# A change to a kernel

A Trainium2 kernel in raw Bass. Each change is traced through the code before it is run; then its result is given, and at the end why.

## The inputs

From the reference program:

~~~python
D_MODEL = 1024
BATCH = 1
SEQ = 256
DEPTH = 2
CTX_LEN = 256
GRID_W = 64
CHUNK = 128
BRANCH_W = 512
N_BRANCH = 3
N_HEADS_RWKV = 8
HEAD_DIM_RWKV = BRANCH_W // N_HEADS_RWKV
DECAY_LORA = 64
AAA_LORA = 64
MV_LORA = 32
GATE_LORA = 128
N_HEADS_RET = 4
HEAD_DIM_RET = BRANCH_W // N_HEADS_RET
N_HEADS_HGRN = 4
HEAD_DIM_HGRN = BRANCH_W // N_HEADS_HGRN
D_FF = 4 * D_MODEL
ROPE_BASE = 10000.0
NORM_EPS = 1e-6
RWKV_LN_EPS = 64e-5
L2_EPS = 1e-12
RWKV_SIZES = (BRANCH_W, BRANCH_W, BRANCH_W, DECAY_LORA, DECAY_LORA, AAA_LORA, AAA_LORA, GATE_LORA)
N_RWKV_IN = 3 * BRANCH_W + 2 * DECAY_LORA + 2 * AAA_LORA + GATE_LORA
N_RET_IN = 4 * BRANCH_W
N_HGRN_IN = 5 * BRANCH_W
N_GATE_IN = N_BRANCH * D_MODEL
N_IN = N_RWKV_IN + N_RET_IN + N_HGRN_IN + N_GATE_IN
kernel_name = 'hybrid_rwkv7_retnet_hgrn2_prefix_dit'
~~~

The reference program's inputs, by name, type and shape:

~~~text
x: float32 [1, 256, 1024]
c: float32 [1, 1024]
ctx: float32 [1, 256, 1024]
c_ctx: float32 [1024]
ada_w: float32 [2, 1024, 6144]
ada_b: float32 [2, 6144]
norm1_w: float32 [2, 1024]
norm2_w: float32 [2, 1024]
w_in: float32 [2, 1024, 9600]
rwkv_mu: float32 [2, 1920]
rwkv_w0: float32 [2, 2, 512]
rwkv_w_up: float32 [2, 2, 64, 512]
rwkv_a0: float32 [2, 2, 512]
rwkv_a_up: float32 [2, 2, 64, 512]
rwkv_g_up: float32 [2, 128, 512]
rwkv_k_k: float32 [2, 512]
rwkv_k_a: float32 [2, 512]
rwkv_r_k: float32 [2, 512]
rwkv_lnx_w: float32 [2, 512]
rwkv_lnx_b: float32 [2, 512]
rwkv_v0: float32 [1, 512]
rwkv_v_down: float32 [1, 1024, 32]
rwkv_v_up: float32 [1, 32, 512]
ret_decay: float32 [2, 2, 4]
hgrn_lb: float32 [2, 2, 512]
hgrn_norm_w: float32 [2, 512]
w_branch: float32 [2, 3, 512, 1024]
w_out: float32 [2, 1024, 1024]
mlp_w1: float32 [2, 1024, 4096]
mlp_w2: float32 [2, 4096, 1024]
final_norm_w: float32 [1024]
~~~

## The kernel

This version passes the check below. Parts that the changes do not touch are left out, as marked.

~~~python
import numpy as np
import concourse.bass as bass
import concourse.mybir as mybir
from contextlib import ExitStack
F32 = mybir.dt.float32
F32R = mybir.dt.float32r
U32 = mybir.dt.uint32
ALU = mybir.AluOpType
ACT = mybir.ActivationFunctionType
P = 128
D = 1024
KT = D // P
N = 512
NC = 256
L = 2
BW = 512
NT = BW // P
C = 64
M = N // C
FF = 4 * D
GRID = 64
# ... lines 22 to 28 stand in the diff
K_STRICT, K_INCL, K_LEV = 512, 640, 768
K_HLEV = 1152
# ... lines 31 to 37 left out
PARTS = dict(mu=15, w0=8, a0=8, kk=4, ka=4, rk=4, lnw=4, lnb=4, v0=4, lb=8, hnw=4, n1=8, n2=8, adab=48, dec=8)
# ... lines 39 to 51 left out
RT_A = 11264
RT_CS, RT_LAG, RT_STRIP = 10240, 14336, 16640
RT_QK, RT_V, RT_O, RT_ROT = 19712, 21760, 23808, 25344
RW_D = [4096, 11776]
RW_SCR, RW_KK, RW_SQ, RW_KS, RW_VT = 19456, 21504, 22016, 22528, 23040
RW_RKV, RW_SMALL, RW_W, RW_VD = 23552, 25088, 26624, 28928
(KR, BT, KTI, LT, TT, ABT, MT, AKT, RR, YK, BTT, KTT, WW) = (
    0, 1024, 1536, 2048, 2560, 3072, 3584, 4096, 4608, 5120, 6144, 6656, 7168)
HG_F, HG_Q, HG_K, HG_A, HG_V, HG_T = 6144, 10240, 14336, 18432, 24576, 26624
# ... lines 61 to 75 stand in the diff
    out += [("ret", l, c, j) for c in range(NT) for j in range(3)]
    out += [("small", l, j) for j in range(3 if l == 0 else 4)]
    out += [("rw", l, c, j) for c in range(NT) for j in (1, 0, 2)]
    out += [("hf", l, h, j) for h in range(4) for j in range(4)]
    return out + [("hi", l, q) for q in range(4)]
def split_order(l):
    out = mixer_order(l)
    for f in range(KT):
        out += [("ga", l, f, b) for b in range(3)] + [("br", l, f, 0), ("br", l, f, 2)]
# ... lines 85 to 88 left out
def schedule_slots():
    out = []
    def ada(*place):
        for what in ADA_AT.get(place, ()):
            if what is not None:
                out.extend(("ada", *what, q) for q in range(4))
    for l in range(L):
        ada("start", l)
        for key in split_order(l):
            out.append(key)
            if key[0] == "ret" and key[3] == 1:
                ada("rk", l, key[2])
# ... lines 101 to 108 stand in the diff
        self.sem, self.name, self.log, self.known, self.n = ctx.enter_context(nc.semaphore(name)), name, log, known, 0
    def step(self, key=None, by=1):
        self.n += by
        if key is not None:
            self.also(key)
        return by
    def also(self, key):
        assert key not in self.log, key
        self.log[key] = (self.name, self.n)
    def at(self, *key):
        if self.known is None:
            return 1
        name, n = self.known[key]
        assert name == self.name, (key, name, self.name)
        return n
# ... lines 124 to 126 left out
        self.loaded, self.held, self.where, self.before = loaded, held, {}, []
# ... lines 128 to 130 left out
        self.before = sorted({self.held[i] for i in range(b, b + self.width) if i in self.held}, key=str)
# ... lines 132 to 136 left out
        drained = [self.known[("drained", *key)] for key in self.before]
# ... lines 138 to 141 left out
def build_program(nc, known, wts, wsm, vec, con, rcon, xin, xscr, vscr, out):
    log = {}
    with ExitStack() as ctx:
        place = {}
        def sb(name, shape, dt=F32):
            t = ctx.enter_context(nc.sbuf_tensor(name, shape, dt))
            place[name] = nc.sbuf_base - 4 * int(np.prod(shape[1:]))
            return t
        ring = sb("weight_ring", [P, RING, SLOT])
        high = sb("weights_high", [P, HIGHS, SLOT], F32R)
        hT = sb("normed", [P, KT, N])
        normed_hi = sb("normed_high", [P, KT, N], F32R)
        vfirst = sb("v_first", [P, NT, N])
# ... lines 155 to 162 stand in the diff
        ring_r = same_place("weight_ring", "weight_ring_parts", [P, RING, SLOT])
        hT_r = same_place("normed", "normed_low_part", [P, KT, N])
# ... lines 165 to 178 left out
        mid_filled, out_filled = counter("mid_filled"), counter("out_filled")
        vec_cond, act_cond = counter("vec_cond"), counter("act_cond")
        vec_norm, act_norm = counter("vec_norm"), counter("act_norm")
        vec_ret, act_ret, pool_ret = counter("vec_ret"), counter("act_ret"), counter("pool_ret")
        vec_rwkv, act_rwkv, pool_rwkv = counter("vec_rwkv"), counter("act_rwkv"), counter("pool_rwkv")
# ... lines 184 to 186 left out
        weights = [counter(f"weights_{i}") for i in range(RING)]
        loaded_vectors, loaded_x = counter("loaded_vectors"), counter("loaded_x")
        loaded_constants = counter("loaded_constants")
        loaded_ret_constants, loaded_small_weights = counter("loaded_ret_constants"), counter("loaded_small_weights")
# ... lines 191 to 206 left out
        split_at = {key: i for i, key in enumerate(splits)}
        def wk(off, n=N):
            return work[:, off:off + n]
# ... lines 210 to 226 left out
        def by_blocks(at, other, b, n, within=1):
# ... lines 228 to 230 left out
        def live(l):
            return [(0, 0, NC), (1, NC, N)] if l < L - 1 else [(1, NC, N)]
# ... lines 233 to 238 stand in the diff
        def ada_steps(rows, what):
            if what is None:
# ... lines 241 to 243 left out
        ret_order = [("P", 0), ("R", 0), ("P", 1), ("A", 0), ("R", 1), ("O", 0), ("P", 2), ("A", 1), ("N", 0), ("R", 2),
                     ("O", 1), ("P", 3), ("A", 2), ("N", 1), ("R", 3), ("O", 2), ("A", 3), ("N", 2), ("O", 3), ("N", 3)]
# ... lines 246 to 255 left out
        def _(eng):
            mm = nc.tensor.matmul
            def slot(*key):
                i = slot_at[key]
                eng.wait_ge(weights[i % RING].sem, 16 * (i // RING + 1))
                return ring[:, i % RING, :]
            def split(*key):
                i, n = slot_at[key], split_at[key]
                eng.wait_ge(vec_split.sem, vec_split.at("weights split", n))
# ... lines 265 to 304 left out
            def tile_sum(rhs, key, n):
# ... lines 306 to 308 left out
                mm(ps[:, 0:n], ones, rhs, start=True, stop=True).then_inc(dense_filled.sem, dense_filled.step(key))
# ... lines 310 to 323 left out
            def norm(l, which):
# ... lines 325 to 331 left out
                mm(ps[:, 0:t1 - t0], ones, work[:, TN + 2560:TN + 2560 + t1 - t0], start=True, stop=True).then_inc(
                    out_filled.sem, out_filled.step(("squares summed", l, which)))
            rows = []
            def modulation(*place):
                for what in ADA_AT.get(place, ()):
                    finished = ada_steps(rows, what)
                    if what is not None:
# ... lines 339 to 350 stand in the diff
                        ps = outb.fill("ada columns", *before)
                        for free in outb.freed():
                            eng.wait_ge(*free)
                        for j in range(4):
                            last = mm(ps[:, 2 * j:2 * j + 2], wk(ROWS2 + P * j, P), kcol(K_SEL, 2), start=True, stop=True)
                        last.then_inc(out_filled.sem, out_filled.step(("ada columns", *before)))
            eng.wait_ge(loaded_vectors.sem, loaded_vectors.at("vectors"))
            eng.wait_ge(act_cond.sem, act_cond.at("cond silu"))
            for l in range(L):
                lo, w, m0 = first_query(l)
                modulation("start", l)
                if l == 0:
                    norm(l, 1)
                for q in range(4):
                    tokens_out("rv", split("rv", l, q), l, q, range(4), True)
                for what, c in ret_order:
                    qk = RT_QK + 1024 * (c % 2)
                    A = RT_A + 1536 * (c % 2)
# ... lines 369 to 373 left out
                    if what == "A":
                        eng.wait_ge(vec_ret.sem, vec_ret.at("roped", l, c))
# ... lines 376 to 394 left out
                        eng.wait_ge(vec_ret.sem, vec_ret.at("drained", "rA", l, c, 2))
                        eng.wait_ge(act_ret.sem, act_ret.at("drained", "rv tile", l, 3))
# ... lines 397 to 431 left out
                        eng.wait_ge(act_rwkv.sem, act_rwkv.at("drained", "small", l, 3))
# ... lines 433 to 480 left out
                        eng.wait_ge(act_rwkv.sem, act_rwkv.at("drained", "vT", l, c))
# ... lines 482 to 490 left out
                                eng.wait_ge(vec_rwkv.sem, vec_rwkv.at("drained", "l1", l, c, d))
                            else:
                                eng.wait_ge(vec_rwkv.sem, vec_rwkv.at("drained", "dT", l, c, d, j - 1))
# ... lines 494 to 499 left out
                            eng.wait_ge(act_rwkv.sem, act_rwkv.at("drained", "Z", l, c, d, j))
                            if j > 1:
                                eng.wait_ge(vec_rwkv.sem, vec_rwkv.at("drained", "dR", l, c, d, j - 1))
# ... lines 503 to 515 left out
                        eng.wait_ge(vec_rwkv.sem, vec_rwkv.at("drained", "dR", l, c, d, 5))
# ... lines 517 to 522 left out
                        eng.wait_ge(act_rwkv.sem, act_rwkv.at("drained", "uk", l, c, d))
# ... lines 524 to 541 left out
                                    eng.wait_ge(vec_rwkv.sem, vec_rwkv.at("S", l, c, d, i))
                                if i == 1:
                                    eng.wait_ge(vec_rwkv.sem, vec_rwkv.at("drained", "pt", l, c, d))
# ... lines 545 to 559 left out
                                eng.wait_ge(vec_rwkv.sem, vec_rwkv.at("S", l, c, d, i))
# ... lines 561 to 564 left out
                                eng.wait_ge(vec_rwkv.sem, vec_rwkv.at("drained", "rr", l, c, d))
# ... lines 566 to 577 left out
                                last.then_inc(out_filled.sem, out_filled.step(("O", l, c, d)))
# ... lines 579 to 625 left out
                def hout(h):
                    eng.wait_ge(act_hgrn.sem, act_hgrn.at("drained", "hl", l, h, 7))
                    eng.wait_ge(act_hgrn.sem, act_hgrn.at("drained", "hl", l, h, 8))
                    if h == 0:
                        eng.wait_ge(act_hgrn.sem, act_hgrn.at("drained", "hi tile", l, 3))
# ... lines 631 to 633 left out
                    A = HG_A + 1536 * h
# ... lines 635 to 653 left out
                for h in range(4):
# ... lines 655 to 658 left out
                    mm(ps[:, 0:w], ones, wk(HG_T + 512 + 512 * (h % 2))[:, lo:N], start=True, stop=True).then_inc(
                        mid_filled.sem, mid_filled.step(("hN", l, h)))
                t0, t1 = rspan(l)
                eng.wait_ge(act_hgrn.sem, act_hgrn.at("drained", "hf", l, 3, 3))
                for f in range(KT):
                    for b in range(3):
                        gate = split("ga", l, f, b)
                        ps = dense.fill("ga", l, f, b)
                        for free in dense.freed():
                            eng.wait_ge(*free)
# ... lines 669 to 676 stand in the diff
                        ps = dense.fill("br", l, f, b)
                        for free in dense.freed():
# ... lines 679 to 719 left out
        def _(eng):
            tt, ts, stt, cp = (nc.vector.tensor_tensor, nc.vector.tensor_scalar, nc.vector.scalar_tensor_tensor,
# ... lines 722 to 731 left out
                        vec_hgrn.sem, vec_hgrn.step(("drained", "hd", l, h) if half else None))
# ... lines 733 to 786 left out
            def weights_low(upto):
                while split_low[0] < upto:
                    n = split_low[0]
                    split_low[0] += 1
                    i = slot_at[splits[n]]
                    o = slice(0, slot_size(splits[n]))
                    eng.wait_ge(weights[i % RING].sem, 16 * (i // RING + 1))
                    eng.wait_ge(act_split.sem, act_split.at("weights high", n))
                    tt(ring_r[:, i % RING, o], ring[:, i % RING, o], high[:, n % HIGHS, o].bitcast(F32), ALU.subtract).then_inc(
# ... lines 796 to 802 stand in the diff
            t = [dcol(D_TMP + 8 * i, 8) for i in range(4)]
            tt(t[0], lbs[0], lbs[1], ALU.max).then_inc(vec_cond.sem, vec_cond.step())
# ... lines 805 to 810 left out
            tt(t[3], t[1], t[2], ALU.add).then_inc(vec_cond.sem, vec_cond.step())
# ... lines 812 to 818 left out
            tt(t[3], t[1], t[2], ALU.add).then_inc(vec_cond.sem, vec_cond.step())
# ... lines 820 to 824 left out
            ts(dcol(D_OML, 16), dcol(D_LOW, 16), -1.0, 1.0, ALU.mult, ALU.add).then_inc(vec_cond.sem, vec_cond.step())
            eng.wait_ge(vec_cond.sem, vec_cond.n)
            rows = []
            def modulation(*place):
                for what in ADA_AT.get(place, ()):
                    for l_, a in ada_steps(rows, what):
                        eng.wait_ge(out_filled.sem, out_filled.at("ada columns", l_, a))
                        ps = outb.get("ada columns", l_, a)[:, 0:8].rearrange("p (j s) -> p j s", s=2)
                        bias = pcol(l_, "adab", 4 * a, 4).rearrange("p (j s) -> p j s", s=1).broadcast_to([P, 4, 2])
                        tt(mods[l_][:, 4 * a:4 * a + 4, :], ps, bias, ALU.add).then_inc(vec_cond.sem, vec_cond.step(("drained", "ada columns", l_, a)))
                        eng.wait_ge(vec_cond.sem, vec_cond.n)
            def norm_scale(l, dst, sc, w):
                wb = pcol(l, w, 0, 8).rearrange("p (j s) -> p j s", s=1).broadcast_to([P, 8, 2])
                stt(dcol(dst, 16).rearrange("p (j s) -> p j s", s=2), mods[l][:, sc:sc + 8, :], 1.0, wb,
                    ALU.add, ALU.mult).then_inc(vec_cond.sem, vec_cond.step(("norm scale", l, w)))
                eng.wait_ge(vec_cond.sem, vec_cond.n)
            eng.wait_ge(loaded_constants.sem, loaded_constants.at("constants"))
            for l in range(L):
                lo, w, m0 = first_query(l)
                modulation("start", l)
                norm_scale(l, D_WS1, 8, "n1")
                ts(dcol(D_HMU, 15), pcol(l, "mu", 0, 15), 0.5, None, ALU.mult).then_inc(vec_cond.sem, vec_cond.step())
                eng.wait_ge(vec_cond.sem, vec_cond.n)
                ts(dcol(D_QMU, 15), pcol(l, "mu", 0, 15), 0.25, None, ALU.mult).then_inc(vec_cond.sem, vec_cond.step())
                eng.wait_ge(vec_cond.sem, vec_cond.n)
                ts(dcol(D_OMU, 15), pcol(l, "mu", 0, 15), -1.0, 1.0, ALU.mult, ALU.add).then_inc(vec_cond.sem, vec_cond.step())
                eng.wait_ge(vec_cond.sem, vec_cond.n)
                ts(dcol(D_OMKA, 4), pcol(l, "ka", 0, 4), -1.0, 1.0, ALU.mult, ALU.add).then_inc(vec_cond.sem, vec_cond.step())
                eng.wait_ge(vec_cond.sem, vec_cond.n)
                eng.wait_ge(act_cond.sem, act_cond.at("ret decay exp", l))
                ts(dcol(D_LG, 8), dcol(D_LG, 8), -1.0, None, ALU.mult).then_inc(vec_cond.sem, vec_cond.step(("vectors derived", l)))
# ... lines 856 to 858 left out
                        add_squares(l, 1, k)
# ... lines 860 to 876 stand in the diff
                    if what == "P":
# ... lines 878 to 883 stand in the diff
                            rot, x_ = wk(RT_ROT + 1024 * (c % 2) + 512 * i)[:, t0:N], wk(qk + 512 * i)[:, t0:N]
                            tt(rot, rot, wk(RT_CS + 512)[:, t0:N], ALU.mult).then_inc(vec_ret.sem, vec_ret.step())
                            eng.wait_ge(vec_ret.sem, vec_ret.n)
                            tt(x_, x_, wk(RT_CS)[:, t0:N], ALU.mult).then_inc(vec_ret.sem, vec_ret.step())
# ... lines 888 to 894 stand in the diff
                            if lo == 0:
                                eng.wait_ge(mid_filled.sem, mid_filled.at("rA", l, c, i))
                                ps = mid.get("rA", l, c, i)
                                tt(wk(A + 512 * i, 256), ps[:, 0:256], wk(S + 128 - 128 * i, 256), ALU.mult).then_inc(vec_ret.sem, vec_ret.step())
                                eng.wait_ge(vec_ret.sem, vec_ret.n)
# ... lines 900 to 903 left out
                            tt(wk(A + 512 * i + 256, 256), ps, wk(S + 384 + 128 - 128 * i, 256),
                                        ALU.mult).then_inc(vec_ret.sem, vec_ret.step())
                            if lo == 0:
                                vec_ret.also(("drained", "rA", l, c, i))
                            elif i == 1:
                                vec_ret.also(("drained", "rA", l, c, 0))
                            eng.wait_ge(vec_ret.sem, vec_ret.n)
                        eng.wait_ge(mid_filled.sem, mid_filled.at("rA", l, c, 2))
                        ps = mid.get("rA", l, c, 2)
                        for i in range(2):
                            tt(wk(A + 1024 + 256 * i, 256), ps[:, 256 * i:256 * i + 256],
                                        wk(S + 128 - 128 * i, 256), ALU.mult).then_inc(vec_ret.sem, vec_ret.step(("drained", "rA", l, c, 2) if i else None))
                            eng.wait_ge(vec_ret.sem, vec_ret.n)
                    if what == "O":
                        eng.wait_ge(out_filled.sem, out_filled.at("rO", l, c))
                        cp(wk(RT_O)[:, lo:N], outb.get("rO", l, c)[:, lo:N]).then_inc(vec_ret.sem, vec_ret.step(("drained", "rO", l, c)))
                        eng.wait_ge(vec_ret.sem, vec_ret.n)
                    if what == "N":
                        eng.wait_ge(act_ret.sem, act_ret.at("ret rms", l, c))
                        tt(wk(RT_O)[:, lo:N], wk(RT_O)[:, lo:N], wk(RT_O + 1024)[:, lo:N], ALU.mult).then_inc(vec_ret.sem, vec_ret.step())
                        eng.wait_ge(vec_ret.sem, vec_ret.n)
                        eng.wait_ge(act_ret.sem, act_ret.at("drained", "rg", l, c))
                        y = wk(Y[YR] + 512 * c)[:, lo:N]
                        tt(y, y, wk(RT_O)[:, lo:N], ALU.mult).then_inc(vec_ret.sem, vec_ret.step(("ret y", l, c)))
                        eng.wait_ge(vec_ret.sem, vec_ret.n)
                def mix(i, dst, key):
# ... lines 930 to 934 left out
                    tt(sides.rearrange("p (r t) -> p r t", t=GRID), grid[:, 1:5, 0:64], grid[:, 1:5, 2:66], ALU.add).then_inc(
# ... lines 936 to 938 left out
                    stt(dst[:, NC:N], sides, dcol(D_QMU + i), dst[:, NC:N], ALU.mult, ALU.add).then_inc(vec_rwkv.sem, vec_rwkv.step())
                    eng.wait_ge(vec_rwkv.sem, vec_rwkv.n)
                    eng.wait_ge(pool_rwkv.sem, pool_rwkv.at("neighbours", l, i))
                    if ctx:
                        stt(dst[:, 0:NC], wk(raw + 654, NC), dcol(D_HMU + i), dst[:, 0:NC], ALU.mult, ALU.add).then_inc(vec_rwkv.sem, vec_rwkv.step())
                        eng.wait_ge(vec_rwkv.sem, vec_rwkv.n)
                    stt(dst[:, NC:N], wk(raw + 654 + NC, NC), dcol(D_QMU + i), dst[:, NC:N], ALU.mult, ALU.add).then_inc(vec_rwkv.sem, vec_rwkv.step(key))
                    eng.wait_ge(vec_rwkv.sem, vec_rwkv.n)
                eng.wait_ge(x_saved.sem, x_saved.at("x saved", l))
# ... lines 948 to 956 stand in the diff
                    def decay_sums(d):
# ... lines 958 to 961 left out
                        nc.vector.tensor_tensor_scan(G, msk, sg, 0.0, ALU.mult, ALU.add).then_inc(vec_rwkv.sem, vec_rwkv.step(("decay sums", l, c, d)))
                        eng.wait_ge(vec_rwkv.sem, vec_rwkv.n)
                    mix(4 + c, k, ("mixed", l, 4 + c))
                    ts(wk(RW_KK), k, pcol(l, "kk", c), None, ALU.mult).then_inc(vec_rwkv.sem, vec_rwkv.step(("kk raw", l, c)))
# ... lines 966 to 968 left out
                    for d in range(2):
                        B = RW_D[d]
                        eng.wait_ge(act_rwkv.sem, act_rwkv.at("a sigmoid", l, c, d))
                        ts(wk(B + KTI), wk(B + BT), pcol(l, "ka", c), dcol(D_OMKA + c), ALU.mult, ALU.add).then_inc(vec_rwkv.sem, vec_rwkv.step(("a read", l, c, d)))
# ... lines 973 to 977 left out
                    tt(ks, wk(RW_D[0] + KTI)[:, lo:N], wk(RW_D[1] + KTI)[:, lo:N], ALU.add).then_inc(vec_rwkv.sem, vec_rwkv.step())
# ... lines 979 to 986 left out
                    eng.wait_ge(act_rwkv.sem, act_rwkv.at("kk rms", l, c))
                    tt(wk(RW_KK), wk(RW_KK), wk(RW_SQ), ALU.mult).then_inc(vec_rwkv.sem, vec_rwkv.step(("kk ready", l, c)))
# ... lines 989 to 1000 left out
                    def values():
# ... lines 1002 to 1028 left out
                        tt(chunks(B + ABT, m0=m0), ps[:, m0:, 64:128], over_chunks(kcol(K_INCL + 64 * d, 64), 64, m0), ALU.mult).then_inc(vec_rwkv.sem, vec_rwkv.step(("drained", "gb", l, c, d)))
# ... lines 1030 to 1038 left out
                        tt(chunks(B + AKT, m0=m0), ps[:, m0:, 64:128], over_chunks(kcol(K_INCL + 64 * d, 64), 64, m0), ALU.mult).then_inc(vec_rwkv.sem, vec_rwkv.step(("drained", "gk", l, c, d)))
# ... lines 1040 to 1048 left out
                                    ALU.subtract).then_inc(vec_rwkv.sem, vec_rwkv.step(("drained", "l1", l, c, d)))
# ... lines 1050 to 1057 left out
                                tt(wk(B + o), wk(B + o), mid.get(n, l, c, d, j), ALU.subtract).then_inc(vec_rwkv.sem, vec_rwkv.step(("drained", n, l, c, d, j)))
                                eng.wait_ge(vec_rwkv.sem, vec_rwkv.n)
                        if j == 2:
                            stt(ks, ks, pcol(l, "rk", c), r[:, lo:N], ALU.mult, ALU.mult).then_inc(vec_rwkv.sem, vec_rwkv.step(("bonus terms", l, c)))
# ... lines 1062 to 1073 left out
                                    ALU.add).then_inc(vec_rwkv.sem, vec_rwkv.step(("drained", "pt", l, c, d)))
# ... lines 1075 to 1082 left out
                                        work[:, B + WW + e:B + WW + e + 1], None, ALU.mult).then_inc(vec_rwkv.sem, vec_rwkv.step(("S", l, c, d, i + 1)))
                            eng.wait_ge(vec_rwkv.sem, vec_rwkv.n)
                            vec_rwkv.also(("drained", "dS", l, c, d, i))
                    eng.wait_ge(out_filled.sem, out_filled.at("O", l, c, 0))
                    cp(wk(RW_SCR)[:, lo:N], outb.get("O", l, c, 0)[:, lo:N]).then_inc(vec_rwkv.sem, vec_rwkv.step(("drained", "O", l, c, 0)))
                    eng.wait_ge(vec_rwkv.sem, vec_rwkv.n)
                    eng.wait_ge(out_filled.sem, out_filled.at("O", l, c, 1))
                    tt(wk(RW_SCR)[:, lo:N], wk(RW_SCR)[:, lo:N], outb.get("O", l, c, 1)[:, lo:N], ALU.add).then_inc(vec_rwkv.sem, vec_rwkv.step(("drained", "O", l, c, 1)))
# ... lines 1091 to 1105 left out
                    eng.wait_ge(big_filled.sem, big_filled.at("gate", l, c))
                    tt(wk(Y[0] + 512 * c)[:, lo:N], wk(RW_SCR)[:, lo:N], big.get("gate", l, c)[:, 0:w], ALU.mult).then_inc(vec_rwkv.sem, vec_rwkv.step(("drained", "gate", l, c)))
# ... lines 1108 to 1143 left out
                weights_low(split_at["hi", l, 3] + HIGHS + 1)
# ... lines 1145 to 1155 left out
                        hgrn_tail(l, h - 1)
                hgrn_tail(l, 3)
# ... lines 1158 to 1164 stand in the diff
                    tt(merged_lo[:, f, t0:t1], wk(MG + 512 * f)[:, t0:t1], merged_hi[:, f, t0:t1].bitcast(F32), ALU.subtract).then_inc(
                        vec_merge.sem, vec_merge.step(("merged split", l, f)))
                    eng.wait_ge(vec_merge.sem, vec_merge.n)
                for f in range(KT):
                    mg = wk(MG + 512 * f)[:, t0:t1]
                    weights_low(split_at["ga", l, f, 2] + HIGHS)
                    for b in range(3):
                        eng.wait_ge(dense_filled.sem, dense_filled.at("br", l, f, b))
                        eng.wait_ge(act_merge.sem, act_merge.at("drained", "ga", l, f, b))
# ... lines 1174 to 1177 left out
                        if b:
                            tt(mg, mg, o, ALU.add).then_inc(vec_merge.sem, vec_merge.step(("merged", l, f) if b == 2 else None))
                            eng.wait_ge(vec_merge.sem, vec_merge.n)
                        weights_low(split_at["ga", l, f, 2] + HIGHS + b)
# ... lines 1182 to 1204 left out
                            vec_mlp.sem, vec_mlp.step(("drained", "m1", l, f)))
# ... lines 1206 to 1219 left out
        def _(eng):
# ... lines 1221 to 1224 left out
            eng.dma_start(kc[:, :], con).then_inc(loaded_constants.sem, loaded_constants.step(("constants",), 16))
# ... lines 1226 to 1231 left out
            def weights_high(upto):
                while split_high[0] < upto:
                    n = split_high[0]
                    split_high[0] += 1
                    i = slot_at[splits[n]]
                    o = slice(0, slot_size(splits[n]))
                    eng.wait_ge(weights[i % RING].sem, 16 * (i // RING + 1))
                    if n >= HIGHS:
                        done = filled_by(splits[n - HIGHS])
                        eng.wait_ge(done.sem, done.at(*last_use(splits[n - HIGHS])))
                    act(high[:, n % HIGHS, o], ring[:, i % RING, o], ACT.Copy).then_inc(
                        act_split.sem, act_split.step(("weights high", n)))
                    eng.wait_ge(act_split.sem, act_split.n)
# ... lines 1245 to 1255 left out
                        eng.wait_ge(vec_merge.sem, vec_merge.at("drained", "ot", l, k))
# ... lines 1257 to 1259 left out
                        eng.wait_ge(vec_mlp.sem, vec_mlp.at("drained", "m2", before, k))
# ... lines 1261 to 1285 left out
            def modulation(*place):
                for what in ADA_AT.get(place, ()):
                    if what is not None:
                        eng.wait_ge(mid_filled.sem, mid_filled.at("ada", *what))
                        if rows:
                            eng.wait_ge(out_filled.sem, out_filled.at("ada columns", *rows[-1]))
                        rows.append(what)
                        act(wk(ROWS2), mid.get("ada", *what), ACT.Copy).then_inc(
                            act_cond.sem, act_cond.step(("drained", "ada", *what)))
                        eng.wait_ge(act_cond.sem, act_cond.n)
# ... lines 1296 to 1304 left out
            eng.wait_ge(loaded_constants.sem, loaded_constants.at("constants"))
            for l in range(L):
                lo, w, m0 = first_query(l)
                act(dcol(D_LG, 8), pcol(l, "dec", 0, 8), ACT.Exp).then_inc(act_cond.sem, act_cond.step(("ret decay exp", l)))
# ... lines 1309 to 1317 left out
                eng.dma_start(wk(RT_CS, 1024), rcon[:, 0:1024]).then_inc(loaded_ret_constants.sem, loaded_ret_constants.step(None, 16))
                eng.dma_start(wk(RT_LAG, 2304), rcon[:, 1024:NRC]).then_inc(loaded_ret_constants.sem, loaded_ret_constants.step(("ret constants", l), 16))
                weights_high(split_at["ret", l, 0, 1] + 1)
                eng.wait_ge(dense_filled.sem, dense_filled.at("rv", l, 3))
                for i in range(4):
                    act(wk(RT_V + 512 * i), dense.get("rv tile", l, i), ACT.Copy).then_inc(act_ret.sem, act_ret.step(("drained", "rv tile", l, i)))
                    eng.wait_ge(act_ret.sem, act_ret.n)
                for what, c in ret_order:
                    qk = RT_QK + 1024 * (c % 2)
                    if what == "P":
                        for i, n in enumerate(("rq", "rk")):
                            eng.wait_ge(dense_filled.sem, dense_filled.at(n, l, c))
                            t0 = lo if n == "rq" else 0
                            if c >= 2:
                                eng.wait_ge(vec_ret.sem, vec_ret.at("roped", l, c - 2))
                                eng.wait_ge(mid_filled.sem, mid_filled.at("rA", l, c - 2, 2))
                            act(wk(qk + 512 * i)[:, t0:N], dense.get(n, l, c)[:, 0:N - t0], ACT.Copy).then_inc(act_ret.sem, act_ret.step())
                            eng.wait_ge(act_ret.sem, act_ret.n)
                            for to, at, o in halves_swapped(c, i):
# ... lines 1337 to 1343 stand in the diff
                            for h in range(4):
                                S, E = RT_STRIP + 768 * h, RT_A + 768 * h
                                act(wk(S, 384), wk(RT_LAG, 384), ACT.Exp, scale=lg(0, h)).then_inc(act_ret.sem, act_ret.step())
                                eng.wait_ge(act_ret.sem, act_ret.n)
                                act(wk(E, 384), wk(RT_LAG + 384, 384), ACT.Exp, scale=lg(1, h)).then_inc(act_ret.sem, act_ret.step())
                                eng.wait_ge(act_ret.sem, act_ret.n)
                                act(wk(S + 384, 384), wk(RT_LAG + 1536, 384), ACT.Exp, scale=lg(0, h)).then_inc(act_ret.sem, act_ret.step())
                                eng.wait_ge(act_ret.sem, act_ret.n)
                                act(wk(E + 384, 384), wk(RT_LAG + 1920, 384), ACT.Exp, scale=lg(1, h)).then_inc(act_ret.sem, act_ret.step(("strip exps", l, h)))
                                eng.wait_ge(act_ret.sem, act_ret.n)
                        modulation("rk", l, c)
                        eng.wait_ge(dense_filled.sem, dense_filled.at("rg", l, c))
# ... lines 1356 to 1367 stand in the diff
                    t0 = 0 if wants_context(l, i) else lo
                    latent = ps[:, NC - t0:N - t0].rearrange("p (r t) -> p r t", t=GRID)
# ... lines 1370 to 1377 left out
                    act_rwkv.also(("own part", l, i))
# ... lines 1379 to 1381 left out
                eng.wait_ge(pool_rwkv.sem, pool_rwkv.at("pads rwkv", l, -1))
# ... lines 1383 to 1394 stand in the diff
                eng.wait_ge(vec_rwkv.sem, vec_rwkv.at("mixed", l, 14))
                act(wk(RW_SMALL + 1024)[:, lo:N], wk(RW_SMALL + 1024)[:, lo:N], ACT.Sigmoid).then_inc(act_rwkv.sem, act_rwkv.step(("small ready", l)))
                eng.wait_ge(act_rwkv.sem, act_rwkv.n)
                for c in range(NT):
                    if c > 0:
                        eng.wait_ge(pool_rwkv.sem, pool_rwkv.at("pads rwkv", l, c - 1))
                    def low_rank(d):
# ... lines 1402 to 1405 left out
                        act_rwkv.also(("decay sigmoid", l, c, d))
# ... lines 1407 to 1409 left out
                        act_rwkv.also(("a sigmoid", l, c, d))
# ... lines 1411 to 1426 left out
                    eng.wait_ge(big_filled.sem, big_filled.at("kk norm", l, c))
# ... lines 1428 to 1441 left out
                            act(dst, mid.get(n, l, c, d).rearrange("p (m t) -> p m t", t=64), ACT.Copy).then_inc(act_rwkv.sem, act_rwkv.step(("drained", n, l, c, d)))
# ... lines 1443 to 1451 left out
                                     ACT.Copy).then_inc(act_rwkv.sem, act_rwkv.step(("drained", "mv", l, c, d)))
                        eng.wait_ge(act_rwkv.sem, act_rwkv.n)
                    for j in range(1, 6):
# ... lines 1455 to 1459 left out
                        if j in (1, 3):
                            modulation(f"level{j}", l, c)
                        if j > 3:
                            weights_high(split_at["rw", l, c, 2] + j - 2)
# ... lines 1464 to 1468 left out
                    weights_high(split_at["rw", l, c, 2] + 4)
                    eng.wait_ge(big_filled.sem, big_filled.at("var", l, c))
# ... lines 1471 to 1477 stand in the diff
                    if what == "P" and i == 1 and h[0] == 4:
                        weights_high(split_at["hi", l, h[1]] + HIGHS + 1)
# ... lines 1480 to 1484 left out
                    elif what == "P" and i == 1:
# ... lines 1486 to 1501 left out
                        elif dd == 2:
# ... lines 1503 to 1506 left out
                            act_hgrn.also(("hq silu", l, h))
# ... lines 1508 to 1511 left out
                        weights_high(split_at["hf", l, h, dd] + HIGHS + 1)
                    elif what == "S" and i < 8:
                        j = i
                        if j < 7:
# ... lines 1516 to 1518 left out
                                eng.wait_ge(mid_filled.sem, mid_filled.at("hl", l, h, j - 2))
# ... lines 1520 to 1525 stand in the diff
                                by_blocks(HG_K + 512 * h + lo, 2048 + b, b, w), ACT.Copy).then_inc(
                                    act_hgrn.sem, act_hgrn.step(("level keys", l, h, j)))
                            eng.wait_ge(act_hgrn.sem, act_hgrn.n)
                    elif what == "S":
                        j = i - 1
                        A = HG_A + 1536 * h
                        eng.wait_ge(mid_filled.sem, mid_filled.at("hl", l, h, j))
                        ps = mid.get("hl", l, h, j)
                        if j == 7:
                            for i, o in enumerate((128, 512, 1152, 1280)):
                                if i < lo // P:
                                    continue
                                act(wk(A + o, P), ps[:, P * i:P * i + P], ACT.Copy).then_inc(act_hgrn.sem, act_hgrn.step(("drained", "hl", l, h, 7) if i == 3 else None))
                                eng.wait_ge(act_hgrn.sem, act_hgrn.n)
                        else:
                            for i in range(2):
                                act(wk(A + 512 * i + 256, 256), ps[:, 256 * i:256 * i + 256], ACT.Copy).then_inc(act_hgrn.sem, act_hgrn.step(("drained", "hl", l, h, 8) if i else None))
# ... lines 1543 to 1558 left out
                for f in range(KT):
                    for b in range(3):
                        i = 3 * f + b
                        eng.wait_ge(dense_filled.sem, dense_filled.at("ga", l, f, b))
                        if i >= 3:
                            eng.wait_ge(vec_merge.sem, vec_merge.at("drained", "br", l, (i - 3) // 3, (i - 3) % 3))
                        act(work[:, MG_T + 512 * (i % 3):MG_T + 512 * (i % 3) + n],
                                     dense.get("ga", l, f, b)[:, 0:n], ACT.Sigmoid).then_inc(act_merge.sem, act_merge.step(("drained", "ga", l, f, b)))
                        eng.wait_ge(act_merge.sem, act_merge.n)
                        if i == 3 * KT - 1:
# ... lines 1569 to 1576 stand in the diff
                    weights_high(split_at["br", l, f, 2] + HIGHS)
                merged_high(KT - 1)
# ... lines 1579 to 1599 left out
        def _(eng):
            tt = nc.gpsimd.tensor_tensor
            eng.wait_ge(loaded_constants.sem, loaded_constants.at("constants"))
            for l in range(L):
# ... lines 1604 to 1621 left out
                def neighbours(i):
                    eng.wait_ge(act_rwkv.sem, act_rwkv.at("raw", l, i))
                    S = RW_SCR + 654
# ... lines 1625 to 1716 left out
        def _(eng):
            for i, key in enumerate(slots):
# ... lines 1719 to 1723 left out
                eng.dma_start(ring[:, i % RING, 0:n], wts[i][:, 0:n]).then_inc(weights[i % RING].sem, weights[i % RING].step(None, 16))
# ... lines 1725 to 1730 left out
    return log
def slot_size(key):
# ... lines 1733 to 1739 stand in the diff
def wsm_up(work, wcol):
    return work[0:32, RW_W + 1792 + wcol.start:RW_W + 1792 + wcol.stop]
def HG_Q_of(dd, h):
    return HG_Q + 2048 * (1 - dd) + 512 * h
def hgrn_order():
    out = []
    for n in range(20):
        for half in range(2):
            out.append(("P", divmod(n, 4), half))
            at = 2 * n + half
            out += [("S", h, at - 8 * (h + 1)) for h in range(4) if 0 <= at - 8 * (h + 1) <= 9]
    return out + [("S", 3, 8), ("O", 0, 0), ("S", 3, 9)] + [("O", h, 0) for h in range(1, 4)]
def ident64(kc):
    return kc[:, K_ID2:K_ID2 + C].rearrange("p (a t) -> p a t", a=1).broadcast_to([P, M, C])
def scores_diag(work, h):
    A = HG_A + 1536 * h
# ... lines 1756 to 1758 left out
def constants():
# ... lines 1760 to 1787 left out
def lay_out(inp):
# ... lines 1789 to 1792 left out
    rw = np.cumsum([0, BW, BW, BW, 128, 128, 128])
# ... lines 1794 to 1828 left out
    small = np.zeros((L, P, 2304), np.float32)
# ... lines 1830 to 1849 left out
    cond = np.stack([inp["c_ctx"], inp["c"][0]])
# ... lines 1851 to 1874 left out
~~~

## The check

Each version is built for the chip and then run in the instruction-level simulator with its race detector on. The run must end, and the outputs must be finite and agree with the reference within bounds. A version can fail by a data race, a semaphore race, a deadlock, NaN or inf, wrong values, a read of memory that it has not written, or a refusal by the build. The simulator fills memory that was never written with NaN and refuses most reads of bytes that still belong to an earlier tile.

## Change 1, to the kernel above

~~~diff
--- before.py
+++ after.py
@@ -22,7 +22,7 @@
 ROWS = (N - NC) // GRID
 SLOT = KT * P
 RING = 6
-HIGHS = 3
+HIGHS = 4
 AHEAD = 3
 DECAY = float(np.exp(-0.5))
 K_ID, K_ONE, K_BONE = 0, 128, 256
@@ -61,15 +61,15 @@
 GATE_HI, MG_HI, MG, Y_HI, MG_T = 6144, 10240, 14336, 18432, 24576
 HID_HI, HID_LO, NORMED_HI, HID_T = 0, 10240, 14336, 18432
 WORK = 29440
+COND = RW_W + 1536
 ROWS2 = 28928
 ADA_AT = {
     ("start", 0): [(0, 0), (0, 1), (0, 2), (0, 3), None],
-    ("rk", 0, 0): [(0, 4)], ("rk", 0, 1): [(0, 5)], ("rk", 0, 2): [(0, 6)],
-    ("kk", 0, 0): [(0, 7)], ("values", 0, 0): [(0, 8)], ("level1", 0, 0): [(0, 9)], ("level3", 0, 0): [(0, 10)],
-    ("kk", 0, 1): [(0, 11)], ("values", 0, 1): [(1, 0)], ("level1", 0, 1): [(1, 1)], ("level3", 0, 1): [(1, 2)],
-    ("kk", 0, 2): [(1, 3)], ("values", 0, 2): [(1, 4)], ("level1", 0, 2): [(1, 5)], ("level3", 0, 2): [(1, 6)],
-    ("kk", 0, 3): [(1, 7)], ("values", 0, 3): [(1, 8)], ("level1", 0, 3): [(1, 9)], ("level3", 0, 3): [(1, 10)],
-    ("out", 0): [(1, 11), None],
+    ("rk", 0, 0): [(0, 4)], ("rk", 0, 1): [(0, 5)], ("rk", 0, 2): [(0, 6)], ("rk", 0, 3): [(0, 7)],
+    ("kk", 0, 0): [(0, 8)], ("values", 0, 0): [(0, 9)], ("level1", 0, 0): [(0, 10)], ("level3", 0, 0): [(0, 11)],
+    ("kk", 0, 1): [(1, 0)], ("values", 0, 1): [(1, 1)], ("level1", 0, 1): [(1, 2)], ("level3", 0, 1): [(1, 3)],
+    ("kk", 0, 2): [(1, 4)], ("values", 0, 2): [(1, 5)], ("level1", 0, 2): [(1, 6)], ("level3", 0, 2): [(1, 7)],
+    ("kk", 0, 3): [(1, 8)], ("values", 0, 3): [(1, 9)], ("level1", 0, 3): [(1, 10)], ("level3", 0, 3): [(1, 11), None],
 }
 def mixer_order(l):
     out = [("rv", l, q) for q in range(4)]
@@ -101,8 +101,6 @@
             if key[0] == "rw" and key[3] == 2:
                 for name in ("kk", "values", "level1", "level3"):
                     ada(name, l, key[2])
-            if key == ("ga", l, 0, 2):
-                ada("out", l)
     return out
 class Steps:
     def __init__(self, ctx, nc, name, log, known):
@@ -155,8 +153,8 @@
         kc = sb("constants", [P, NCONST])
         par = sb("vectors", [P, NPAR])
         der = sb("derived", [P, NDER])
-        cond = sb("condition_columns", [P, KT * 32])
         work = sb("work", [P, WORK])
+        cond = work[:, COND:COND + 32 * KT]
         psum = ctx.enter_context(nc.psum_tensor("psum", [P, 4096], F32))
         def same_place(of, name, shape, at=0):
             return nc.alloc_sbuf_tensor_at(name, shape, F32R, offset=place[of] + 4 * at)
@@ -233,6 +231,8 @@
         def rspan(l):
             s = live(l)
             return s[0][1], s[-1][2]
+        def ahead(l):
+            return HIGHS if l == 0 else HIGHS + 1
         def first_query(l):
             lo = rspan(l)[0]
             return lo, N - lo, lo // C
@@ -339,12 +339,14 @@
                         ps = mid.fill("ada", *what)
                         for free in mid.freed():
                             eng.wait_ge(*free)
-                        s = [slot("ada", *what, q) for q in range(4)]
-                        for k in range(KT):
-                            g = 32 * (k % 4)
-                            last = mm(ps[g:g + 32, :], cond[:, 32 * k:32 * k + 32], s[k // 2][:, BW * (k % 2):BW * (k % 2) + BW],
-                                      start=(k < 4), stop=(k >= 4))
-                        last.then_inc(mid_filled.sem, mid_filled.step(("ada", *what)))
+                        for q in range(4):
+                            s = slot("ada", *what, q)
+                            for k in (2 * q, 2 * q + 1):
+                                g = 32 * (k % 4)
+                                last = mm(ps[g:g + 32, :], cond[:, 32 * k:32 * k + 32], s[:, BW * (k % 2):BW * (k % 2) + BW],
+                                          start=(k < 4), stop=(k >= 4))
+                            last.then_inc(mid_filled.sem, mid_filled.step(("ada", *what, q)))
+                        mid_filled.also(("ada", *what))
                     for before in finished:
                         eng.wait_ge(loaded_constants.sem, loaded_constants.at("constants"))
                         eng.wait_ge(act_cond.sem, act_cond.at("drained", "ada", *before))
@@ -669,8 +671,6 @@
                         for k in range(KT):
                             last = rounded(ps[:, 0:w], gate, (normed_hi[:, k, t0:t1], hT_r[:, k, t0:t1]), k, k == 0, k == KT - 1)
                         last.then_inc(dense_filled.sem, dense_filled.step(("ga", l, f, b)))
-                    if f == 0:
-                        modulation("out", l)
                     for b in range(3):
                         if b != 1:
                             branch = split("br", l, f, b)
@@ -796,7 +796,7 @@
                         vec_split.sem, vec_split.step(("weights split", n)))
                     eng.wait_ge(vec_split.sem, vec_split.n)
             split_low = [0]
-            nc.vector.memset(cond[:, :], 0.0).then_inc(vec_cond.sem, vec_cond.step(("columns clear",)))
+            nc.vector.memset(cond, 0.0).then_inc(vec_cond.sem, vec_cond.step(("columns clear",)))
             eng.wait_ge(vec_cond.sem, vec_cond.n)
             eng.wait_ge(loaded_vectors.sem, loaded_vectors.at("vectors"))
             lbs = [pcol(l, "lb", 0, 8) for l in range(L)]
@@ -860,17 +860,6 @@
                 weights_low(split_at["rv", l, 2])
                 tail(l, 1)
                 weights_low(split_at["ret", l, 0, 1] + 1)
-                for h in range(4):
-                    S = RT_STRIP + 768 * h
-                    eng.wait_ge(act_ret.sem, act_ret.at("strip exps", l, h))
-                    tt(wk(S, 384), wk(S, 384), wk(RT_LAG + 768, 384), ALU.mult).then_inc(vec_ret.sem, vec_ret.step())
-                    eng.wait_ge(vec_ret.sem, vec_ret.n)
-                    tt(wk(RT_A + 768 * h, 384), wk(RT_A + 768 * h, 384), wk(RT_LAG + 1152, 384), ALU.mult).then_inc(vec_ret.sem, vec_ret.step())
-                    eng.wait_ge(vec_ret.sem, vec_ret.n)
-                    tt(wk(S, 768), wk(S, 768), wk(RT_A + 768 * h, 768), ALU.add).then_inc(vec_ret.sem, vec_ret.step())
-                    eng.wait_ge(vec_ret.sem, vec_ret.n)
-                    ts(wk(S, 768), wk(S, 768), float(P) ** -0.5, None, ALU.mult).then_inc(vec_ret.sem, vec_ret.step(("strip", l, h)))
-                    eng.wait_ge(vec_ret.sem, vec_ret.n)
                 for what, c in ret_order:
                     qk = RT_QK + 1024 * (c % 2)
                     A = RT_A + 1536 * (c % 2)
@@ -878,6 +867,8 @@
                         weights_low(split_at["ret", l, c, 2] + 1)
                         modulation("rk", l, c)
                     if what == "R":
+                        if c == 0:
+                            eng.wait_ge(loaded_ret_constants.sem, loaded_ret_constants.at("ret constants", l))
                         for i, n in enumerate(("rq", "rk")):
                             eng.wait_ge(act_ret.sem, act_ret.at("drained", n, l, c))
                             t0 = lo if n == "rq" else 0
@@ -888,7 +879,19 @@
                             eng.wait_ge(vec_ret.sem, vec_ret.n)
                             tt(x_, x_, rot, ALU.add).then_inc(vec_ret.sem, vec_ret.step(("roped", l, c) if i else None))
                             eng.wait_ge(vec_ret.sem, vec_ret.n)
-                            weights_low(split_at["ret", l, c, i] + HIGHS + 1)
+                            weights_low(split_at["ret", l, c, i] + ahead(l))
+                    if (what, c) == ("A", 0):
+                        for h in range(4):
+                            S = RT_STRIP + 768 * h
+                            eng.wait_ge(act_ret.sem, act_ret.at("strip exps", l, h))
+                            tt(wk(S, 384), wk(S, 384), wk(RT_LAG + 768, 384), ALU.mult).then_inc(vec_ret.sem, vec_ret.step())
+                            eng.wait_ge(vec_ret.sem, vec_ret.n)
+                            tt(wk(RT_A + 768 * h, 384), wk(RT_A + 768 * h, 384), wk(RT_LAG + 1152, 384), ALU.mult).then_inc(vec_ret.sem, vec_ret.step())
+                            eng.wait_ge(vec_ret.sem, vec_ret.n)
+                            tt(wk(S, 768), wk(S, 768), wk(RT_A + 768 * h, 768), ALU.add).then_inc(vec_ret.sem, vec_ret.step())
+                            eng.wait_ge(vec_ret.sem, vec_ret.n)
+                            ts(wk(S, 768), wk(S, 768), float(P) ** -0.5, None, ALU.mult).then_inc(vec_ret.sem, vec_ret.step(("strip", l, h)))
+                            eng.wait_ge(vec_ret.sem, vec_ret.n)
                     if what == "A":
                         S = RT_STRIP + 768 * c
                         for i in range(2):
@@ -948,9 +951,9 @@
                 weights_low(split_at["small", l, 2] + 1)
                 for j in range(3):
                     mix(12 + j, wk(RW_SMALL + 512 * j), ("mixed", l, 12 + j))
-                    weights_low(split_at["small", l, j] + HIGHS + 1)
+                    weights_low(min(split_at["small", l, j] + HIGHS, split_at["rw", l, 0, 2]) + 1)
                 if l > 0:
-                    weights_low(split_at["small", l, 3] + HIGHS + 1)
+                    weights_low(min(split_at["small", l, 3] + HIGHS, split_at["rw", l, 0, 2]) + 1)
                 for c in range(NT):
                     r, k = wk(RW_RKV), wk(RW_RKV + 512)
                     vv = vfirst[:, c, :] if l == 0 else wk(RW_RKV + 1024)
@@ -1158,7 +1161,6 @@
                 for b in range(3):
                     for k in range(NT):
                         branch_low(b, k)
-                modulation("out", l)
                 norm_scale(l, D_WS2, 32, "n2")
                 def merged_low(f):
                     eng.wait_ge(act_merge.sem, act_merge.at("merged high", l, f))
@@ -1337,7 +1339,7 @@
                                 act(work[to, o + t0:o + N], dense.get(n, l, c)[at, 0:N - t0], ACT.Copy).then_inc(
                                     act_ret.sem, act_ret.step(("drained", n, l, c) if to.start else None))
                                 eng.wait_ge(act_ret.sem, act_ret.n)
-                            weights_high(split_at["ret", l, c, i] + HIGHS + 1)
+                            weights_high(split_at["ret", l, c, i] + ahead(l))
                         if c == 0:
                             eng.wait_ge(loaded_ret_constants.sem, loaded_ret_constants.at("ret constants", l))
                             lg = lambda dd, h: dcol(D_LG + 4 * dd + h)
@@ -1356,12 +1358,13 @@
                         act(wk(Y[YR] + 512 * c)[:, lo:N], dense.get("rg", l, c)[:, 0:w], ACT.Silu).then_inc(act_ret.sem, act_ret.step(("drained", "rg", l, c)))
                         tables(LOG_EXP)
                         eng.wait_ge(act_ret.sem, act_ret.n)
-                        weights_high(split_at["ret", l, c, 2] + HIGHS + 1)
+                        weights_high(split_at["ret", l, c, 2] + (HIGHS - 1 if l == 0 else HIGHS + 1))
                     if what == "N":
                         eng.wait_ge(dense_filled.sem, dense_filled.at("rN", l, c))
                         rsqrt(act_ret, wk(RT_O + 1024)[:, lo:N], dense.get("rN", l, c)[:, 0:w], 1.0 / P, "rms", ("ret rms", l, c), ("drained", "rN", l, c))
                 eng.wait_ge(vec_ret.sem, vec_ret.at("ret y", l, 3))
-                eng.dma_start(wk(RW_W, 2304), wsm[l]).then_inc(loaded_small_weights.sem, loaded_small_weights.step(("small weights", l), 16))
+                n = 1536 if l == 0 else 2304
+                eng.dma_start(wk(RW_W, n), wsm[l][:, 0:n]).then_inc(loaded_small_weights.sem, loaded_small_weights.step(("small weights", l), 16))
                 def raw(i, dst, ps, key):
                     if i != 12:
                         eng.wait_ge(vec_rwkv.sem, vec_rwkv.at("mixed", l, last_mixed[0]))
@@ -1383,12 +1386,12 @@
                 for j in range(3):
                     eng.wait_ge(big_filled.sem, big_filled.at("small", l, j))
                     raw(12 + j, wk(RW_SMALL + 512 * j), big.get("small", l, j), ("drained", "small", l, j))
-                    weights_high(split_at["small", l, j] + HIGHS + 1)
+                    weights_high(min(split_at["small", l, j] + HIGHS, split_at["rw", l, 0, 2]) + 1)
                 if l > 0:
                     eng.wait_ge(big_filled.sem, big_filled.at("small", l, 3))
                     act(work[0:32, RW_VD:RW_VD + N], big.get("small", l, 3)[0:32, :], ACT.Copy).then_inc(act_rwkv.sem, act_rwkv.step(("drained", "small", l, 3)))
                     eng.wait_ge(act_rwkv.sem, act_rwkv.n)
-                    weights_high(split_at["small", l, 3] + HIGHS + 1)
+                    weights_high(min(split_at["small", l, 3] + HIGHS, split_at["rw", l, 0, 2]) + 1)
                 eng.wait_ge(vec_rwkv.sem, vec_rwkv.at("mixed", l, 12))
                 act(wk(RW_SMALL), wk(RW_SMALL), ACT.Tanh).then_inc(act_rwkv.sem, act_rwkv.step())
                 eng.wait_ge(act_rwkv.sem, act_rwkv.n)
@@ -1471,7 +1474,7 @@
                     rsqrt(act_rwkv, wk(RW_SCR + 1024)[:, lo:N], big.get("var", l, c)[:, 0:w], 1.0 / 64, "ln", ("rwkv rms", l, c),
                           ("drained", "var", l, c))
                     tables(SIGMOID)
-                eng.wait_ge(vec_rwkv.sem, vec_rwkv.at("drained", "gate", l, 3))
+                eng.wait_ge(vec_rwkv.sem, vec_rwkv.at("drained", "O", l, 3, 1))
                 if l == 0:
                     eng.dma_start(vscr, vfirst[:, :, :]).then_inc(v_saved.sem, v_saved.step(("v first saved",), 16))
                 for what, h, i in hgrn_order():
@@ -1520,6 +1523,8 @@
                             elif h > 1:
                                 eng.wait_ge(mid_filled.sem, mid_filled.at("hl", l, h - 2, 6 - j))
                             b = 1 << j
+                            if h == 0 and j == 0:
+                                eng.wait_ge(vec_rwkv.sem, vec_rwkv.at("drained", "gate", l, 3))
                             if l == 0 and h == 0 and j == 0:
                                 eng.wait_ge(v_saved.sem, v_saved.at("v first saved"))
                             act(key_mix[:, h % 2, j % 2, lo:N].rearrange("p (n s b) -> p n s b", s=2, b=b),
@@ -1569,8 +1574,6 @@
                             tables(LOG_EXP)
                             eng.dma_start(work[:, X:X + KT * N], xscr).then_inc(x_back.sem, x_back.step(("x back", l), 16))
                         weights_high(split_at["ga", l, f, b] + HIGHS)
-                    if f == 0:
-                        modulation("out", l)
                     weights_high(split_at["br", l, f, 2] + HIGHS - 1)
                     if f > 0:
                         merged_high(f - 1)
@@ -1733,7 +1736,7 @@
     return NT * P if key[0] == "br" and key[3] == 2 else SLOT
 def last_use(key):
     kind, l, *i = key
-    return {"ada": lambda: ("ada", l, i[0]), "ret": lambda: (("rq", "rk", "rg")[i[1]], l, i[0]), "rv": lambda: ("rv", l, *i),
+    return {"ada": lambda: ("ada", l, *i), "ret": lambda: (("rq", "rk", "rg")[i[1]], l, i[0]), "rv": lambda: ("rv", l, *i),
             "small": lambda: ("small", l, *i), "rw": lambda: ("rkv", l, *i), "hi": lambda: ("hi", l, *i),
             "hf": lambda: ("hf", l, *i), "ga": lambda: ("ga", l, *i), "br": lambda: ("br", l, i[0], i[1] or 1),
             "out": lambda: ("ot", l, *i), "m1": lambda: ("m1", l, *i), "m2": lambda: ("m2", l, *i)}[kind]()
~~~

### Trace

1. The hunks, in order.
- `HIGHS` 3 to 4: `high` grows by one slot of 1024 floats, and every look-ahead written with `HIGHS` moves.
- `COND = RW_W + 1536`, and the `ADA_AT` tables: `("rk",0,3)` is new, `("out",0)` goes, and the last `None` sits at `("level3",0,3)`.
- `schedule_slots`: the `ada("out", l)` slots go.
- `cond` becomes a view of `work`, columns 28160..28416.
- `ahead(l)` is 4 for l=0 and 5 for l=1.
- PE `ada`: one `mid_filled` increment per quarter.
- The "out" modulation is removed on PE, Vector and ACT.
- `memset(cond, ...)`.
- Vector: the strip block moves from before `ret_order` to `("A",0)`, with a new constants wait at `R` 0.
- `weights_low`/`weights_high` limits change in ret and small.
- Small weights DMA: 1536 columns at l=0.
- ACT: the wait before hgrn becomes `("drained","O",l,3,1)`, and the gate wait moves to the first `key_mix` write.
- `last_use` for `ada` becomes per quarter.

2. Space. `high` adds 4096 bytes per partition and dropping `cond` returns 1024, so the net is 3072. The named tensors come to 24576 (ring) + 16384 (high) + 16384 + 16384 + 8192 + 117760 = 199680. `NCONST`, `NPAR`, `NDER` and the other tensors are not printed, so the total cannot be formed. The usable amount in the Trainium skill's SBUF page is about 208 KiB, or 212992. About 13 KB remains for constants and vectors; nothing printed exceeds it.

3. Does anything else write 28160..28416 while `cond` is live? `cond` is cleared by Vector at the start, gets its columns before `"cond silu"`, and is last read by PE at `level3` of c=3 in l=0.
- Ret: `RT_ROT` ends at 25344+2048 = 27392, the strips end at 19712.
- Rwkv: `RW_SMALL` ends at 26624, `RW_W` with `n = 1536` ends at exactly 28160, and `RW_VD` starts at 28928, as does `ROWS2`.
- Hgrn: `HG_T + 512 + 512*(h % 2)` ends at 28160, and comes later anyway.
- `TN`, used by norm at the start, is defined in omitted lines; its `TN + 2560` row cannot be placed. That stays open.

4. Does l=0 read small-weight columns from 1536 on? `wsm_up` reads from `RW_W + 1792` on partitions 0:32, the same width as `work[0:32, RW_VD...]`, which is written only under `if l > 0`. That is the value mixing of l=1. Columns 1536..1792 have no printed reader. At l=1 the full 2304 columns are loaded after `"ret y"`, long after the last use of `cond`.

5. New `ada` counting. For q=0..3, k is 2q and 2q+1, so g runs 0,32,64,96,0,32,64,96. k<4 starts each quadrant and k>=4 adds. The order of the matmuls and their flags is unchanged. `also(("ada", *what))` records the count of the fourth increment, which ACT's `mid_filled.at("ada", *what)` finds. The keys `("ada",l,a,q)` are new and unique, and `last_use` returns them as `("ada", l, *i)`. A ring slot can now be refilled after its own quarter; PE matmuls complete in program order, so that increment covers both reads of the slot.

6. `ADA_AT` coverage. Start has (0,0..3); rk has 4..7; kk, values, level1 and level3 of c=0 have 8..11; c=1..3 have (1,0)..(1,11). All 24 are present. `schedule_slots` calls `ada("rk", l, key[2])` for every c, and PE, Vector and ACT call it with c, so rk 3 is met by all. `norm_scale(l, D_WS2, 32, ...)` reads a=8,9 of layer 0, drained far earlier.

7. The flush at `("level3",0,3)`: can PE hang? PE fills (1,11), writes the columns of (1,10), then for `None` waits for `("drained","ada",1,11)`. ACT makes that copy in its own `modulation("level3")`, after waiting for the columns of (1,10), which PE has just issued. A cycle would need ACT or Vector to be held, ahead of that call, by work PE issues later. The placement in PE's j loop is left out. The start flush has the same form, (0,3) then `None`, but at another place. Undecided, with no printed line against it.

8. Ring look-ahead in ret, l=0. Slots per c: rq s, rk s+1, ada s+2..s+5, rg s+6, next rq s+7, next rk s+8. Let n be the split index of rq. ACT after rq asks up to n+4 exclusive, that is next rq. Its slot needs rk used, and `high` needs split n-1 used. PE's rk needs its low part: Vector made it at `R` c-1, i=1 (limit n-3+1+4 = n+2, through rk), or before the loop for c=0. ACT has drained rq first, so this closes.
After rk the limit reaches next rk at s+8, which needs ada quarter 0 used. PE computes it right after rk; earlier `mid` contents are drained at A c-2 or earlier modulations. The old expression `HIGHS + 1`, now +5, would reach one split further, and `ahead` avoids that. The rg limit `HIGHS - 1` gives n+5 exclusive, already reached.

9. Small, l=0: small0..2 are m..m+2, and rw 0 is m+3..m+5. Limits are m+5, m+6, m+6 exclusive. m+5 reuses `high` of m+1, done when small1 is done, and ring slot of rg 3. The cap stops before the ada slots that follow rw j=2. For l=1 the last index is m+6, needing m+2; it closes at small2.

10. hi, ga, br. hi 3 is z, and limit z+5 reaches br(0,0) at z+4, now contiguous since the "out" slots are gone; it needs z used, which holds. With ga2 = q, ACT supplies through q+3 at ga2 and q+4 after br; Vector asks q+3, q+3, q+4, q+5. q+5 comes from ACT at the next f, b=0, which waits only for ga(f+1,0) and the drain of br(f,0), both before Vector's request. On the last f, `weights_high(... + HIGHS)` reaches q+5 before `merged_high`. No cycle.

11. The strip move. `R` 0 reads `RT_CS`; formerly the strip-exps wait covered it, now the added `loaded_ret_constants` wait does. The strips use 11264..14336 and 16640..19712 and read `RT_LAG` between them; `R` 0 and `P` 1 use from 19712 on, and `RT_CS` and `Y[YR]` below 11264. The strips are finished, with waits, before the `rA` products write `RT_A`. Vector at `P` 1 needs rg 1 from ACT, which does not wait for a strip in the printed lines.

12. Early hgrn on ACT. What remains of rwkv after O(3,1)? Vector's layer norm tail, in `RW_SCR` (from 19456) and `vv` (`vfirst` at l=0, `RW_RKV + 1024` at l=1), the write to `Y[0]`, and PE's gate matmul, among others. `P` for head 0 writes, among others, F, Q, K: 6144..18432, which lie in `RW_D`; Vector's `S` work there precedes O, and PE's O matmuls are complete. The gate matmul reads `RW_W`, but hf is filled by later PE matmuls, which complete in order. ACT's `HG_A` writes and `key_mix` (which the `v_saved` wait ties to `vfirst`) come with `S`; the first is h=0, i=0 at step 8, and the gate wait stands in front of it. Pool's hgrn lines are left out.

13. Weighing. No printed line gives a certain fault. Possible ones: a hang at the level3 flush, or an overlap of `TN` with `cond`, both resting on omitted lines. The riskiest new access is ACT's hgrn write ahead of the rwkv gate, closed by the disjoint ranges below 18432, by the order of PE's matmuls and by the gate wait before `key_mix`. The limits were adjusted consistently, so a pass is the forecast.

Verdict before the run: it passes the check (chance of passing: 70 in 100).

### Result

The version passed the check. It also gave the right result on a Trainium2 chip.

## Why change 1 passed

A near version deadlocked:

~~~text
DeadlockException: Deadlock detected!
simulate(): machine quiescent with 6 timeline(s) still parked — deadlock:
  Core 0: DVE waits for ACT, ACT waits for SP, SP waits for PE, PE waits for DVE.
  Core 0: DVE is stuck at I-18733 (TensorTensor, kernel.py:926): act_ret (Sem112) is 41 and must be >= 43. ACT I-24509 (Activation, kernel.py:1230) would add 1, but comes 3 instructions after I-24505, where ACT is stuck; 70 more instructions would add to it.
  Core 0: ACT is stuck at I-24505 (EventSemaphore, just before kernel.py:1244): weights_5 (Sem130) is 112 and must be >= 128. SP I-29859 (DMACopy, kernel.py:1727) would add 16, but SP is stuck at it; 62 more instructions would add to it.
[cut]
~~~

From that version to this one:

~~~diff
--- before.py
+++ after.py
@@ -1359,5 +1359,5 @@
                         tables(LOG_EXP)
                         eng.wait_ge(act_ret.sem, act_ret.n)
-                        weights_high(split_at["ret", l, c, 2] + ahead(l))
+                        weights_high(split_at["ret", l, c, 2] + (HIGHS - 1 if l == 0 else HIGHS + 1))
                     if what == "N":
                         eng.wait_ge(dense_filled.sem, dense_filled.at("rN", l, c))
~~~

The tightest place is ACT's look-ahead after `rg` in the layer 0 retention loop. The line `weights_high(split_at["ret", l, c, 2] + (HIGHS - 1 if l == 0 else HIGHS + 1))` adds 3, so it stops at the next `rk`, already split after this `rk`.

The near version's `ahead(l)` adds 4 and reaches the next `rg`. `weights_5` must be 128, so the ring load is index 47. The order gives 16 `ada` slots, 4 `rv`, then 7 per c, so 47 is `rg` of c=3 and ACT stands in `("P", 2)`. Index 47 reuses the slot of 41, `rq` of c=3, so SP waits for PE to use that.

PE needs the low part of that `rq`, which Vector first makes at `("R", 2)` through `weights_low(split_at["ret", l, c, i] + ahead(l))`. `("N", 0)` comes before it in `ret_order`, and there Vector waits for `"ret rms"`, which ACT issues only after `("P", 2)`. That closes the reported cycle. The message does not name PE's own wait; that `rq` split is likely. The rule comes from the code: an in-order queue must not ask for a ring slot whose previous user depends on that queue's later work.

The trace in hindsight. Step 8 decided it: it counted the `rg` limit as n+5 exclusive, "already reached", which recounts as n+2+3 against n+1+4. It did not work out that one more split needs s+13, hence s+7, the next `rq`; and step 13 ranked the early hgrn write as riskier. Step 10 is false in one point, though its conclusion stands: `weights_high(split_at["br", l, f, 2] + HIGHS)` stands inside the f loop, so ACT asks for q+5 at the end of every f, after `merged_high(f - 1)`, and not first at the next f. Steps 3, 7 and 12 rested partly on left-out lines: the place of `TN`, PE's call at `level3`, and Pool's hgrn work. The pass settles for the simulator, and the correct chip result supports, that the flush does not hang and that no overlap spoils `cond`; it also settles the space total left open in step 2.

To carry over. When extra loads are interleaved in a shared ring, recount each look-ahead limit in ring slots, find the slot's previous user, and check that this user needs nothing the waiting engine issues later.
